# A change to a kernel

A Trainium2 kernel in raw Bass for eight cores. Each change is traced through the code before it is run; then its result is given, and at the end why.

## The inputs

From the reference program:

~~~python
D_MODEL = 1024
BATCH = 1
SEQ = 1024
DEPTH = 2
DEC_BATCH = 8
DEC_SEQ = 4
PAST_LEN = 512
PAGE_SIZE = 128
N_A_LAYERS = DEPTH // 2
N_B_LAYERS = DEPTH - N_A_LAYERS
SSM_GROUP = 16
SSM_GROUPS = D_MODEL // SSM_GROUP
SSM_STATE = 64
DT_MIN = 0.001
DT_MAX = 0.1
N_HEADS = 8
HEAD_DIM = D_MODEL // (2 * N_HEADS)
V_DIM = 2 * HEAD_DIM
Q_DIM = N_HEADS * 2 * HEAD_DIM
KV_DIM = Q_DIM + N_HEADS * V_DIM
D_FF = 4 * D_MODEL
NUM_BUCKETS = 32
MAX_DISTANCE = 128
Q_BLOCK = 128
N_MOD = 6
ALPHA = (2.0 * DEPTH) ** 0.25
BETA = (8.0 * DEPTH) ** -0.25
LN_EPS = 1e-5
NEG_INF = -1e30
kernel_name = "yoco_s5_diffattn_decoder_step"
~~~

The reference program's inputs, by name, type and shape, before any split over the cores:

~~~text
x_prompt: float32 [1, 1024, 1024]
x_sample: float32 [8, 4, 1024]
state_ssm_re: float32 [1, 8, 64, 64]
state_ssm_im: float32 [1, 8, 64, 64]
cache_k: float32 [40, 128, 8, 2, 64]
cache_v: float32 [40, 128, 8, 128]
page_table: int32 [8, 4]
c_prompt: float32 [1, 1024]
c_sample: float32 [8, 1024]
rel_bias: float32 [32, 8]
w_ada: float32 [2, 1024, 6144]
b_ada: float32 [2, 6144]
ln_g: float32 [2, 2, 1024]
ln_b: float32 [2, 2, 1024]
ssm_lam_re: float32 [1, 64, 64]
ssm_lam_im: float32 [1, 64, 64]
ssm_log_dt: float32 [1, 64]
ssm_b_re: float32 [1, 64, 64, 16]
ssm_b_im: float32 [1, 64, 64, 16]
ssm_c_re: float32 [1, 64, 16, 64]
ssm_c_im: float32 [1, 64, 16, 64]
ssm_d: float32 [1, 1024]
ssm_w_glu_a: float32 [1, 1024, 1024]
ssm_w_glu_b: float32 [1, 1024, 1024]
w_ada_kv: float32 [1024, 2048]
b_ada_kv: float32 [2048]
w_kv: float32 [1024, 2048]
attn_w_q: float32 [1, 1024, 1024]
attn_lam: float32 [1, 4, 64]
attn_subln_g: float32 [1, 128]
attn_w_o: float32 [1, 1024, 1024]
mlp_w1: float32 [2, 1024, 4096]
mlp_w2: float32 [2, 4096, 1024]
~~~

## The kernel

This version passes the check below. Parts that the changes do not touch are left out, as marked.

~~~python
import math
from contextlib import ExitStack, contextmanager
import numpy as np
import concourse.bass as bass
from concourse import mybir
F32 = mybir.dt.float32
F32R = mybir.dt.float32r
I32 = mybir.dt.int32
ALU = mybir.AluOpType
ACT = mybir.ActivationFunctionType
P = 128
D = 1024
KT = D // P
# ... lines 14 to 18 left out
OWN = SEQ // NCORES
OT = OWN + NS
NCH = 3
CH = NT // NCH
LASTP = SEQ - 2 * CH
NC2 = 1 + NB
G, GC, NP = 64, 16, 64
# ... lines 26 to 33 left out
RING = 12
TW = OWN + ST
# ... lines 36 to 40 left out
WC = 256
NSL = D // WC
ADAS, ADA_SLOTS = 3, (NMOD - 2) * (D // WC)
# ... lines 44 to 49 left out
class Chain:
    def __init__(self, eng, sem):
        self.eng, self.sem, self.n, self.base = eng, sem, 0, 0
# ... lines 53 to 56 left out
    def turn(self, i, per_turn, before=0):
# ... lines 58 to 77 left out
def constants():
    ident = np.eye(P, dtype=np.float32)
# ... lines 80 to 90 left out
    return {"c_line": line, "c_comp": comp.reshape(P, 2), "c_ident": ident, "c_select": select.reshape(P, GB * P),
            "c_comb": comb.reshape(P, H * ST), "c_bucket": bucket_onehot()}
def params_block(nc, a, m):
    MAG = 12582912.0
    with ExitStack() as c:
        sb = lambda n, s, d=F32: c.enter_context(nc.sbuf_tensor(n, s, d, side="right"))
# ... lines 97 to 112 left out
        signal = c.enter_context(semaphores(nc))
        S = lambda n: signal(n)
# ... lines 115 to 120 left out
        blk = c.enter_context(nc.Block())
# ... lines 122 to 136 left out
        for half, (x, y) in enumerate((("ssm_c_re", "ssm_c_im"), ("ssm_c_im", "ssm_c_re"))):
            dst = (crow, crowx)[half]
            for k, src in enumerate((x, y)):
                tables.append((dst[:, :, k * NP:(k + 1) * NP],
                               a[src][0].rearrange("(t g) h p -> (g h) t p", g=GB)))
        for half, (x, y) in enumerate((("state_ssm_re", "state_ssm_im"), ("state_ssm_im", "state_ssm_re"))):
            dst = (hrow, hrowx)[half]
            for k, src in enumerate((x, y)):
                tables.append((dst[:, k * NP:(k + 1) * NP], a[src][0, 0]))
        n_tables = len(tables)
        @blk.sync
        def _(sp):
            for out, src in ((cond[0:1, :], a["c_prompt"]), (cond[1:NC2, :], a["c_sample"]), (m.ident[:], a["c_ident"])):
# ... lines 150 to 155 left out
            for s in range(2 * NSL):
                sp.dma_start(m.wada[:, s], first[:, :, s * WC:(s + 1) * WC]).then_inc(ada_in[s], 16)
# ... lines 158 to 166 left out
        def _(pool):
            for n, (dst, value) in enumerate(((m.ones[:], 1.0 / D), (m.eps[:], LN_EPS),
                                              (relx[32:33, :], NEG))):
                pool.memset(dst, value).then_inc(relx_set, 1)
# ... lines 171 to 182 left out
            pool.tensor_tensor(m.dskipd[:], m.ident[0:GC, 0:GC].rearrange("h (o j) -> h o j", o=1).to_broadcast([GC, G, GC]),
                               m.dskip[:].rearrange("h (g o) -> h g o", o=1).to_broadcast([GC, G, GC]), ALU.mult)
        @blk.scalar
        def _(act):
# ... lines 187 to 191 left out
            for s in range(2 * NSL):
                act.wait_ge(row_done, s + 1)
                act.copy(m.arows[:, s // NSL, (s % NSL) * WC:(s % NSL + 1) * WC], m.ps[0:NC2, s % 4, 0:WC]).then_inc(rows_out, 1)
            act.wait_ge(b_turned, 2)
            act.copy(m.bat[:], m.ps[:, 6, 0:112]).then_inc(b_out, 1)
            act.copy(m.lnt[:], m.ps[:, 7, 0:65]).then_inc(b_out, 1)
# ... lines 198 to 203 left out
            for j in range(2):
                act.copy(m.spread[:, j, :].rearrange("p (t g) -> p t g", g=GB),
                         m.ps[:, 6, 0:GB * 16].rearrange("p (g j t) -> p j t g", g=GB, j=2)[:, j]).then_inc(spread_out, 1)
            act.copy(xst[:], m.ps[:, 5, 0:KT * ST].rearrange("p (k t) -> p k t", t=ST)).then_inc(spread_out, 1)
            act.wait_ge(turned_out, 5)
            for n in range(L):
                act.copy(m.ptr[:, n, :], m.pt[:, L - 1 - n, :])
                act.copy(m.ptr[:, L + n, :], m.pt[:, IMP + L - 1 - n, :])
        @blk.vector
        def _(v):
# ... lines 214 to 283 left out
            for _ in range(3):
# ... lines 285 to 298 left out
            lo, hi = slice(0, NP), slice(NP, P)
            for half in (lo, hi):
# ... lines 301 to 304 left out
            ts(rows[:, IMP:IMP + NPOW, lo], ai[:], -1.0, None, ALU.mult)
            v.tensor_copy(rows[:, IMP:IMP + NPOW, hi], ai[:])
            v.tensor_copy(rows[:, ROTS:ROTS + NROT, lo], rs[:])
            ts(rows[:, ROTS:ROTS + NROT, hi], rs[:], -1.0, None, ALU.mult)
            ts(rows[:, EIS, lo], t(2), -1.0, None, ALU.mult)
            ch(v.tensor_copy(rows[:, EIS, hi], t(2)))
# ... lines 311 to 315 left out
            def out(dst, src):
# ... lines 317 to 319 left out
                v.tensor_copy(dst, src).then_inc(turned_out, 1)
# ... lines 321 to 347 left out
        def _(pe):
            pe.wait_ge(sct_ready, 1)
            for k in range(KT):
                q = pe.transpose(m.ps[:, 5, k * NC2:(k + 1) * NC2], cond[:, k * P:(k + 1) * P], m.ident[0:NC2, 0:NC2])
            q.then_inc(sct_turned, 1)
            pe.wait_ge(sct_ready, 2)
            for s in range(2 * NSL):
# ... lines 355 to 357 left out
                for k in range(KT):
                    q = pe.matmul(m.ps[0:NC2, s % 4, 0:WC], m.sct[:, k, :], m.wada[:, s, k, :], start=(k == 0), stop=(k == KT - 1))
# ... lines 360 to 362 left out
            pe.transpose(m.ps[:, 6, 0:112], brows1[:], m.ident[0:112, 0:112]).then_inc(b_turned, 1)
            pe.transpose(m.ps[:, 7, 0:65], brows2[:], m.ident[0:65, 0:65]).then_inc(b_turned, 1)
            pe.wait_ge(b_out, 2)
            for j in range(2):
                for t in range(KT):
                    q = pe.matmul(m.ps[:, 7, (j * KT + t) * NC2:(j * KT + t + 1) * NC2], m.arows[:, j, t * P:(t + 1) * P],
                                  m.ident[0:NC2, 0:NC2], start=True, stop=True)
            q.then_inc(mod_turned, 1)
            pe.wait_ge(xs_in, 16)
            for k in range(KT):
                pe.transpose(m.ps[:, 5, k * ST:(k + 1) * ST], xrow[:, k * P:(k + 1) * P], m.ident[0:ST, 0:ST])
# ... lines 374 to 379 left out
            idg = m.ident[0:G, 0:G]
# ... lines 381 to 397 left out
            for first, src, free in ((0, crow, 7), (3, crowx, 10)):
                pe.wait_ge(turned_out, free)
                for j in range(2):
                    for t in range(4):
                        q = pe.transpose(m.ps[:, first + j, t * P:(t + 1) * P], src[:, 4 * j + t, :], m.ident[:])
# ... lines 403 to 406 left out
def ada_slot(a, n):
    layer, first = divmod(2 * D + n * WC, 6 * D)
    w = a["w_ada"][layer] if layer < 2 else a["w_ada_kv"]
    return w.rearrange("(k p) n -> p k n", p=P)[:, :, first:first + WC]
def ssm_block(nc, a, m):
    with ExitStack() as c:
        sb = lambda n, s, d=F32: c.enter_context(nc.sbuf_tensor(n, s, d, side="right"))
        signal = c.enter_context(semaphores(nc))
        S = lambda n: signal(n)
        NU = NCK + NB
        xnat = sb("xnat", [P, L, P])
        wada = sb("wada2", [P, ADAS, KT, WC])
# ... lines 419 to 426 left out
        arow = low[2 * GC:2 * GC + NC2, 0:4 * WC].rearrange("b (j n) -> b j n", j=2)
# ... lines 428 to 432 left out
        before = sb("before", [P, GB, NCK + 1])
# ... lines 434 to 447 left out
        blk = c.enter_context(nc.Block())
        UNITS = ADA_PER // 2
        row_bank = lambda unit: 3 if unit % UNITS == 1 else 7
# ... lines 451 to 454 left out
        def _(sp):
# ... lines 456 to 473 left out
            for n in range(ADAS):
                load_ada(n)
            sp.wait_ge(zero_ready, len(zeros))
            for i in range(KT):
                load_samples(i)
                if i + 1 < KT:
                    load_x(i + 1)
                load_ada(i * ADA_PER + ADAS)
                sp.wait_ge(kb_ready, i + 1)
                for s in range(L):
                    sp.dma_start(tz[s * GC:(s + 1) * GC, :, :],
# ... lines 485 to 490 stand in the diff
                sp.dma_start(a[f"o_ssm_{re}_prompt"][0, 0], sout[0][:, cols]).then_inc(m.stored, 16)
                sp.dma_start(a[f"o_ssm_{re}_sample"][0, 0], sout[1][:, cols]).then_inc(m.stored, 16)
        @blk.gpsimd
        def _(pool):
            ch = Chain(pool, pool_chain)
            for n, (dst, value) in enumerate(zeros):
                pool.memset(dst, value).then_inc(zero_ready, 1)
                pool.wait_ge(zero_ready, n + 1)
            PER = 3 * NROT
            for i in range(0, KT):
                ch.turn(i, PER)
# ... lines 502 to 516 left out
        def _(act):
            act.wait_ge(zero_ready, len(zeros))
            def regroup(i):
                act.wait_ge(x_in, i * 16 + 16)
                act.copy(xg.rearrange("c g (t h) -> c g t h", h=GC),
                         xnat[:].rearrange("c t (g h) -> c g t h", h=GC)).then_inc(regrouped, 1)
            def keep_row(unit):
# ... lines 524 to 526 left out
                act.copy(arow[:, unit % 2], m.ps[0:NC2, row_bank(unit), :]).then_inc(arow_ready, 1)
                act.wait_ge(arow_ready, unit + 1)
                act.dma_start(a["s_mod"][:, unit * 2 * WC:(unit + 1) * 2 * WC], arow[:, unit % 2]).then_inc(arow_out[unit % 2], 16)
            def turn(i, s, last):
# ... lines 531 to 537 left out
                act.copy(w[:], m.ps[:, 4:6, :].rearrange("p u (g q) -> p (u g) q", q=P)).then_inc(w_out, 1)
                if not last:
# ... lines 540 to 550 left out
                act.copy(m.hhi[:, bass.ds(i, 1), 0:SEQ].rearrange("p o (c t) -> p (o t) c", t=L),
                         m.ps[:, 0:2, :].rearrange("p u (t c) -> p (u t) c", c=NCK))
                act.copy(m.hhi[:, bass.ds(i, 1), SEQ:SEQ + ST].rearrange("p o (b t) -> p (o t) b", t=ST),
# ... lines 554 to 559 left out
        def _(pe):
# ... lines 561 to 563 left out
            def ada(n):
                unit = n // 2
                if n % 2 == 0 and unit >= 1 and row_bank(unit) == 7:
                    pe.wait_ge(arow_ready, unit if unit % UNITS == 0 else unit - 1)
                pe.wait_ge(ada_in[n % ADAS], 16 * (n // ADAS + 1))
                for k in range(KT):
                    q = pe.matmul(m.ps[0:NC2, row_bank(unit), (n % 2) * WC:(n % 2 + 1) * WC], m.sct[:, k, :], wada[:, n % ADAS, k, :],
                                  start=(k == 0), stop=(k == KT - 1))
                q.then_inc(ada_used, 1)
            def turn(i, s, last):
# ... lines 574 to 577 left out
                for g in range(GB):
                    q = pe.transpose(bank(2, g), xg[:, g, :], m.ident[:])
# ... lines 580 to 584 left out
                for g in range(GB):
                    q = pe.transpose(bank(4, g), wt[:, g, :, :], m.ident[:])
# ... lines 587 to 619 left out
                for t in range(L):
                    pe.transpose(bank(0, t), gy[:, t, :], m.ident[:])
                for t in range(ST):
                    q = pe.transpose(m.ps[:, 6, t * NB:(t + 1) * NB], gys[:, t, :], m.ident[0:NB, 0:NB])
# ... lines 624 to 626 left out
            pe.transpose(m.ps[0:G, 0, 0:P], last_state[:], m.ident[:]).then_inc(st_done, 1)
            for b in range(NB):
                q = pe.transpose(m.ps[0:G, 1 + b // 4, (b % 4) * P:(b % 4 + 1) * P], ss[:, b, :], m.ident[:])
            q.then_inc(st_done, 1)
        @blk.vector
        def _(v):
# ... lines 633 to 655 left out
            def turn(i, s, last):
# ... lines 657 to 692 left out
                if not last:
                    generate(i + 1, 1 - s)
                v.wait_ge(g_hi, i + 1)
                for dst, src in (
                    (lambda x: x[:, bass.ds(i, 1), 0:SEQ].rearrange("p o (c t) -> p (o t) c", t=L),
                     m.ps[:, 0:2, :].rearrange("p u (t c) -> p (u t) c", c=NCK)),
                    (lambda x: x[:, bass.ds(i, 1), SEQ:SEQ + ST].rearrange("p o (b t) -> p (o t) b", t=ST),
                     m.ps[:, 6, 0:ST].rearrange("p (t b) -> p t b", b=NB))):
                    q = tt(dst(m.hlo), src, dst(m.hhi).bitcast(F32), ALU.subtract)
                q.then_inc(g_lo, 1)
            generate(0, 0)
            first, PER = ch.n, 12
            turns(v, turn)
            assert ch.n == PER - first, ch.n
            v.wait_ge(st_done, 1)
            v.tensor_copy(sout[0], m.ps[0:G, 0, 0:P]).then_inc(st_copied, 1)
# ... lines 709 to 719 stand in the diff
            sp.wait_ge(free or self.lo_ready, count or n - 1)
        for dst, src in pieces:
            sp.dma_start(dst, src).then_inc(self.landed[n % 2], 16)
    def landed_by(self, n):
        glu = min(n, KT - 2 + n % 2)
        return 32 * (glu // 2 + 1) + 16 * (n // 2 - glu // 2)
    def cut_hi(self, act, n, done=None, count=None, slot=None):
        slot = n if slot is None else slot
# ... lines 728 to 738 stand in the diff
    def wait_cut(self, pe, n):
        pe.wait_ge(self.lo_ready, n + 1)
    def parts(self, n, k):
        return tuple(x[:, n % 2].rearrange("p (k n) -> p k n", k=k) for x in (self.hi, self.lo))
def three_pass(pe, out, lhs, rhs, first, last):
    pe.matmul(out, lhs[0], rhs[0], start=first, stop=False)
    pe.matmul(out, lhs[1], rhs[0], start=False, stop=False)
    return pe.matmul(out, lhs[0], rhs[1], start=False, stop=last)
def chunk(n):
    return slice(n * CH, (n + 1) * CH)
def gated_add(v, ch, m, src, gate, tile, n, free, tmp):
    w = LASTP if n == NCH - 1 else CH
    gp, gs = (m.modt[:, tile + gate * KT, b:b + 1] for b in range(NC2))
    xt = m.x[:, tile, :]
    if n == NCH - 1:
        ch(v.tensor_tensor(tmp, src[:, w:CH], gs.to_broadcast([P, NS]), ALU.mult))
# ... lines 755 to 762 stand in the diff
    def __init__(self, S, name, n, pool_tiles):
        self.n, self.pool_tiles = n, pool_tiles
        (self.mean_done, self.centred, self.squared, self.var_done, self.std_ready, self.scaled, self.samples_ready,
         self.h_ready, self.hi_ready, self.pool_low, self.dve_low) = (S(f"{name}_{step}") for step in (
             "mean", "centred", "squared", "var", "std", "scaled", "samples", "h", "hi", "pool_low", "dve_low"))
    def work(self, m, i):
        return m.kt[:, :, chunk(i)]
    def mean(self, pe, m, i, summed, count):
        pe.wait_ge(summed, count)
        if i >= 1:
            pe.wait_ge(self.centred, i)
# ... lines 774 to 792 left out
    def scale(self, v, ch, m, i):
# ... lines 794 to 797 left out
        if i == NCH - 1:
            v.wait_ge(self.scaled, NCH)
            coef = lambda x: x[:, self.n, :, 1:NC2].to_broadcast([P, KT, NS])
            dst = self.work(m, i)[:, :, LASTP:CH]
            ch(v.tensor_tensor(dst, m.x[:, :, SEQ:NT], coef(m.cs), ALU.mult))
            v.tensor_tensor(dst, dst, coef(m.cb), ALU.add).then_inc(self.samples_ready, 1)
    def modulate(self, act, m, i):
# ... lines 805 to 814 left out
        act.copy(m.hhi[:, :, chunk(i)], work).then_inc(self.hi_ready, 1)
    def low(self, engine, m, i, tiles, done):
        engine.wait_ge(self.hi_ready, i + 1)
        engine.tensor_tensor(m.hlo[:, tiles, chunk(i)], self.work(m, i)[:, tiles], m.hhi[:, tiles, chunk(i)].bitcast(F32),
# ... lines 819 to 850 left out
def modulate(v, ch, m, dst, n, tiles=slice(0, KT)):
    parts = ((0, slice(0, OWN)), (1, slice(OWN, TW)))
    wide = lambda x, b, w: x[:, n, tiles, b:b + 1].to_broadcast([P, tiles.stop - tiles.start, w])
    for b, cols in parts:
        q = v.tensor_tensor(dst[:, tiles, cols], m.xo[:, tiles, cols], wide(m.cs, b, cols.stop - cols.start), ALU.mult)
    ch(q)
    for b, cols in parts:
        q = v.tensor_tensor(dst[:, tiles, cols], dst[:, tiles, cols], wide(m.cb, b, cols.stop - cols.start), ALU.add)
    return q
def first_layer_block(nc, a, m, st):
    with ExitStack() as c:
        signal = c.enter_context(semaphores(nc))
        S = lambda n: signal("f_" + n)
        tmp = c.enter_context(nc.sbuf_tensor("f_tmp", [P, NS], F32, side="right"))
        sig, prod = m.pair[:, 0:2], m.pair[:, 2:4]
        relu, sq = m.pair[:, 0:2], m.pair[:, 2:4]
        pair_done, sig_ready, pair_out, x_done, glu_sums = S("pair"), S("sig"), S("pair_out"), S("x_done"), S("glu_sums")
        up_done, down_done, relu_ready, bank_free, hid_hi, hid_lo, mlp_sums, gained = (
            S("up"), S("down"), S("relu"), S("free"), S("hid_hi"), S("hid_lo"), S("mlp_sums"), S("gained"))
        done, kv_free, half_added, values_in = S("done"), S("kv_free"), S("half"), S("values_in")
        turned, copied = S("turned"), S("copied")
        modulated, chain = S("modulated"), S("dve")
        norm0, norm1 = Norm(S, "n0", 0, 3), Norm(S, "n1", 1, 0)
        rows_turned, rows_copied, pads, arows_in, arows_turned, mods_read = (
            S("rows_turned"), S("rows_copied"), S("pads"), S("arows_in"), S("arows_turned"), S("mods_read"))
        LATE = (NMOD - 2) * KT
        xrows = m.kt[:].rearrange("p h t -> p (h t)")[:, 0:SEQ // P * D].rearrange("p (t f) -> p t f", f=D)
# ... lines 878 to 885 stand in the diff
        pairs = [(t, n) for t in range(KT - 2) for n in range(NCH)]
        pairs += [(t, n) for n in range(NCH) for t in range(KT - 2, KT)]
        glu_end = [max(p for p, (t, _) in enumerate(pairs) if t == tile) + 1 for tile in range(KT)]
        HK, TURNS, UP, DOWN = 4, DFF // (4 * P), 4 * NCH, KT * NCH
        TURN = UP + DOWN
        ups = [[(f, n) for f in range(HK) for n in range(NCH)] for _ in range(TURNS)]
        ups[0] = [(f, n) for n in range(NCH) for f in range(HK)]
        downs = [[(t, n) for t in range(KT) for n in range(NCH)] for _ in range(TURNS)]
        downs[-1] = [(t, n) for n in range(NCH) for t in range(KT)]
        W1, LAST = KT, TURNS - 1
        KV0 = W1 + 4 * TURNS
        khi, klo = m.kk[:, 0], m.kk[:, 1]
        up_end = lambda e, half: max(g for g, (f, _) in enumerate(ups[e]) if f // 2 == half) + 1
        last_a = max(g for g, (t, _) in enumerate(downs[-1]) if t < KT // 2) + 1
        TT, KS, QS, TPS = SEQ // P + 1, D // WC, D // WC, WC // P
        order = [("k", s) for s in range(KS)] + [(what, s) for s in range(KS) for what in ("q", "v")]
        SLOTS = len(order)
        place = {x: n for n, x in enumerate(order)}
        cut_of = {n: KV0 + sum(what != "q" for what, _ in order[:n]) for n, (what, _) in enumerate(order) if what != "q"}
        groups = [(n, "k", t, ck) for ck in range(NCH) for n in range(2) for t in range(TPS)]
        groups += [(n, what, t, ck) for n, (what, _) in enumerate(order) if n >= 2
                   for ck in range(NCH if what == "k" else 1) for t in range(TT if what == "v" else TPS)]
        end = [max(g for g, x in enumerate(groups) if x[0] == n) + 1 for n in range(SLOTS)]
        first_q = groups.index((place["q", 0], "q", 0, 0))
        rows = m.v[:, TT - 1, :]
        cols = lambda w: w.rearrange("(k p) n -> p k n", p=P)
# ... lines 912 to 918 stand in the diff
                    parts, src = KT, w1[:, :, e * HK * P + j * WC:e * HK * P + (j + 1) * WC]
                else:
                    parts, src = HK, w2[:, e * HK:(e + 1) * HK, (j - 2) * 512:(j - 1) * 512]
            else:
# ... lines 923 to 932 stand in the diff
                    for b in range(NC2):
                        sp.dma_start(arows[:, b, :], a["s_mod"][b].rearrange("(r f) -> r f", f=P)).then_inc(arows_in, 16)
                    st.load(sp, 1, pieces(1))
            def load_projection(n):
                before = n - 2
                if before < 0:
                    st.load(sp, KV0 + n, pieces(KV0 + n))
                elif order[before][0] == "q":
                    st.load(sp, KV0 + n, pieces(KV0 + n), done, end[before])
                else:
                    st.load(sp, KV0 + n, pieces(KV0 + n), st.lo_ready, cut_of[before] + 1)
            for n in range(2, KV0):
                st.load(sp, n, pieces(n))
# ... lines 946 to 961 left out
        def _(pool):
# ... lines 963 to 969 left out
                    pool.tensor_tensor(m.xsum[:, chunk(n)], m.xsum[:, chunk(n)], m.x[:, t, chunk(n)], ALU.add).then_inc(summed, 1)
            def add_glu(first, last):
                for p in range(first, last):
                    add_up(pairs, p, x_done, p + 1, glu_sums)
            def add_mlp(first, last):
                for g in range(first, last):
                    add_up(downs[-1], g, bank_free, LAST * TURN + UP + g + 1, mlp_sums)
            def hidden_low(e, first, last):
                for g in range(first, last):
                    f, n = ups[e][g]
                    pool.wait_ge(hid_hi, e * UP + g + 1)
# ... lines 981 to 986 stand in the diff
                st.cut_lo(pool, t + 2)
            add_glu(18, 22)
            norm0.low_pool(pool, m, 0)
            st.cut_lo(pool, W1)
            add_glu(22, 24)
            st.cut_lo(pool, W1 + 1)
            norm0.low_pool(pool, m, 1)
            hidden_low(0, 0, 4)
            norm0.low_pool(pool, m, 2)
            for e in range(TURNS):
                if e > 0:
# ... lines 998 to 1006 left out
            st.cut_lo(pool, KV0)
            add_mlp(last_a, DOWN)
            for n in range(1, SLOTS):
                if n in cut_of:
                    st.cut_lo(pool, cut_of[n], KV0 + n)
        @blk.scalar
        def _(act):
            def sigmoid(p):
                act.wait_ge(pair_done, p + 1)
                if p >= 2:
                    act.wait_ge(pair_out, p - 1)
                act.activation(sig[:, p % 2], m.ps[:, 2 * (p % 3) + 1, 0:CH], ACT.Sigmoid).then_inc(sig_ready, 1)
            def squares(e, first, last):
                for g in range(first, last):
                    f, n = ups[e][g]
                    act.wait_ge(up_done, e * UP + g + 1)
                    act.activation(relu[:, g % 2], m.ps[:, g % 6, 0:CH], ACT.Relu).then_inc(relu_ready, 1)
                    act.wait_ge(bank_free, e * TURN + g + 1)
                    act.copy(khi[:, f, chunk(n)], sq[:, g % 2]).then_inc(hid_hi, 1)
            def keep_rows(first, last):
# ... lines 1027 to 1040 stand in the diff
            norm0.square(act, m, 0)
            sigmoid(21)
            norm0.deviation(act, m, 0)
            norm0.modulate(act, m, 0)
            st.cut_hi(act, W1, pair_done, glu_end[KT - 2])
            sigmoid(22)
            norm0.square(act, m, 1)
            sigmoid(23)
            st.cut_hi(act, W1 + 1, pair_done, glu_end[KT - 1])
            norm0.deviation(act, m, 1)
            norm0.modulate(act, m, 1)
            norm0.square(act, m, 2)
# ... lines 1053 to 1055 left out
            for e in range(TURNS):
                if e > 0:
                    st.cut_hi(act, W1 + 4 * e + 1, down_done, e * DOWN)
                half = up_end(e, 0)
                squares(e, 4 if e == 0 else 0, half)
                st.cut_hi(act, W1 + 4 * e + 2, up_done, e * UP + half)
                squares(e, half, UP)
                st.cut_hi(act, W1 + 4 * e + 3, up_done, (e + 1) * UP)
                if e < LAST:
                    st.cut_hi(act, W1 + 4 * e + 4, down_done, e * DOWN + DOWN // 2)
# ... lines 1066 to 1069 left out
            st.cut_hi(act, KV0, down_done, LAST * DOWN + last_a)
            norm1.deviation(act, m, 1)
            st.cut_hi(act, KV0 + 1, down_done, TURNS * DOWN)
# ... lines 1073 to 1077 left out
            for n in range(2, SLOTS):
                if n in cut_of:
                    st.cut_hi(act, cut_of[n], done, held_by[cut_of[n] - 2], KV0 + n)
        @blk.vector
        def _(v):
# ... lines 1083 to 1089 left out
            def hidden(e, first, last):
                for g in range(first, last):
# ... lines 1092 to 1096 left out
            def add(e, first, last):
                for g in range(first, last):
# ... lines 1099 to 1101 left out
            def keep(first, last):
                for g in range(first, last):
# ... lines 1104 to 1113 left out
                    elif what == "v":
                        if s == 0 and t == TT - 1:
                            v.wait_ge(m.stored, 64 + 32)
                        q = v.tensor_copy(m.v[:, t, s * WC:(s + 1) * WC], m.ps[:, g % 6, 0:WC])
# ... lines 1118 to 1126 left out
            for n in range(NCH):
                v.wait_ge(rows_copied, tiles_for[n])
# ... lines 1129 to 1172 left out
            norm1.low_dve(v, m, 2)
            ch(v.tensor_copy(m.xo[:], m.x[:, :, NT - OT:NT]))
            coef = lambda o: m.lna[:, o + KT:o + 2 * KT].rearrange("p (k o) -> p k o", o=1).to_broadcast([P, KT, OT])
            ch(v.tensor_tensor(m.xo[:], m.xo[:], coef(0), ALU.mult))
            ch(v.tensor_tensor(m.xo[:], m.xo[:], coef(32), ALU.add))
            modulate(v, ch, m, m.oh, 3).then_inc(modulated, 1)
            keep(4, len(groups))
        @blk.tensor
        def _(pe):
            halves = lambda x: [x[:, h * KT * P:(h + 1) * KT * P].rearrange("p (k n) -> p k n", n=P) for h in range(2)]
            def glu_half(p, j):
                t, n = pairs[p]
# ... lines 1185 to 1192 stand in the diff
                                   [x[:, k, chunk(n)] for x in (m.hhi, m.hlo)], k == 0, k == KT - 1)
                if j == 1:
                    q.then_inc(pair_done, 1)
            def glu(p):
                for j in range(2):
                    glu_half(p, j)
            def bank(e, g):
                if e * TURN + g >= 6:
                    pe.wait_ge(bank_free, e * TURN + g - 5)
                else:
                    pe.wait_ge(pair_out, len(pairs) - 2 + g // 2)
                return m.ps[:, g % 6, 0:CH]
            def up(e, first, last):
                for g in range(first, last):
# ... lines 1207 to 1210 left out
                    w = st.parts(W1 + 4 * e + f // 2, KT)
# ... lines 1212 to 1216 left out
            def down(e, first, last):
                for g in range(first, last):
                    t, n = downs[e][g]
                    st.wait_cut(pe, W1 + 4 * e + 2 + t // 4)
                    w = st.parts(W1 + 4 * e + 2 + t // 4, HK)
# ... lines 1222 to 1228 left out
            def turn_keys(n, first):
                for h in range(H):
                    q = pe.transpose(m.ps[0:n, 6 + h // 4, (h % 4) * P:(h % 4 + 1) * P], m.kt[:, h, first:first + n], m.ident[:])
                q.then_inc(turned, 1)
            def project(first, last):
                for g in range(first, last):
                    n, what, t, ck = groups[g]
                    if g == first_q:
                        pe.wait_ge(kv_free, end[KS - 1])
                        turn_keys(P, SEQ - P)
                        pe.wait_ge(copied, 1)
                        turn_keys(ST, SEQ)
# ... lines 1241 to 1247 stand in the diff
                    if what == "k" and n == 0 and t == 0:
                        norm1.wait_input(pe, ck)
                    if g >= 6:
                        pe.wait_ge(kv_free, g - 5)
                    else:
                        pe.wait_ge(bank_free, TURNS * TURN + g - 5)
                    start = t * P if t < TT - 1 else NT - P
                    cols_ = slice(t * P, (t + 1) * P)
                    for k in range(KT):
                        x = (m.hhi, m.hlo)
                        ends = k == 0, k == KT - 1
                        if what == "k":
                            q = three_pass(pe, m.ps[:, g % 6, 0:CH], [y[:, k, cols_] for y in w], [y[:, k, chunk(ck)] for y in x], *ends)
                        elif what == "v":
                            q = three_pass(pe, m.ps[:, g % 6, 0:WC], [y[:, k, start:start + P] for y in x], [y[:, k, :] for y in w], *ends)
                        else:
                            q = pe.matmul(m.ps[:, g % 6, 0:TW], w[:, k, cols_], m.oh[:, k, 0:TW], start=ends[0], stop=ends[1])
                    q.then_inc(done, 1)
# ... lines 1266 to 1291 stand in the diff
            norm0.mean(pe, m, 0, glu_sums, pairs.index((KT - 1, 0)) + 1)
            glu(21)
            norm0.variance(pe, m, 0)
            glu(22)
            norm0.mean(pe, m, 1, glu_sums, pairs.index((KT - 1, 1)) + 1)
            glu(23)
            norm0.variance(pe, m, 1)
            up(0, 0, 1)
            norm0.mean(pe, m, 2, glu_sums, len(pairs))
            up(0, 1, 4)
            norm0.variance(pe, m, 2)
# ... lines 1303 to 1325 left out
def attention_block(nc, a, m):
    with ExitStack() as c:
        sb = lambda n, s, d=F32: c.enter_context(nc.sbuf_tensor("t_" + n, s, d, side="right"))
        signal = c.enter_context(semaphores(nc))
        S = lambda n: signal("t_" + n)
# ... lines 1331 to 1360 left out
        blk = c.enter_context(nc.Block())
# ... lines 1362 to 1371 left out
        def _(sp):
# ... lines 1373 to 1380 left out
            for dst, src in once:
                sp.dma_start(dst, src).then_inc(once_in, 16)
            for h in range(1, H):
                load_bias(h)
            sp.dma_start(m.wo0[:].rearrange("p (k n) -> p k n", k=KT),
                         a["attn_w_o"][0].rearrange("(k p) n -> p k n", p=P)[:, :, 0:WC]).then_inc(wo_in, 16)
            sp.wait_ge(wo_in, 16)
        @blk.gpsimd
        def _(pool):
            for n, (dst, value) in enumerate(((pastb[:], 0.0), (newb[:], 0.0), (qbd[:], 0.0), (m.o[:, :, OWN + ST:OT], 0.0))):
                pool.memset(dst, value).then_inc(zeroed, 1)
# ... lines 1392 to 1409 left out
        def _(act):
            act.wait_ge(zeroed, 2)
            for dst, src in tables:
                act.dma_start(dst, src).then_inc(tables_in, 16)
# ... lines 1414 to 1421 left out
            def keep_pages(h):
                act.wait_ge(ktp_done, h + 1)
                act.copy(ktp[:, h, :], m.ps[:, 6, :]).then_inc(ktp_out, 1)
            exps(0)
            exps(1)
            for h in range(H):
# ... lines 1428 to 1430 left out
                act.copy(wt[:, h % 2].rearrange("p t q -> p (t q)"),
# ... lines 1432 to 1442 left out
            act.copy(sv[:].rearrange("p b e -> p (b e)"), m.ps[:, 6, 256:512]).then_inc(pv_copied, 1)
        @blk.tensor
        def _(pe):
# ... lines 1446 to 1461 left out
            def turn_pages(h):
# ... lines 1463 to 1465 left out
                for g in range(NPG):
                    q = pe.transpose(m.ps[:, 6, g * P:(g + 1) * P], kp[:, g, h * P:(h + 1) * P], m.ident[:])
# ... lines 1468 to 1499 left out
            for h in range(H):
# ... lines 1501 to 1505 left out
                for t in range(KB):
                    q = pe.transpose(m.ps[:, 4 + t // 4, (t % 4) * P:(t % 4 + 1) * P], lg[h % LB][0][:, t * P:(t + 1) * P], m.ident[:])
# ... lines 1508 to 1522 left out
            for b in range(2):
                q = pe.transpose(m.ps[:, 6, b * P:(b + 1) * P], sv[:, b, :], m.ident[:])
            q.then_inc(pv_turned, 1)
        @blk.vector
        def _(v):
# ... lines 1528 to 1565 left out
            for half in range(2):
                part = slice(half * HD, (half + 1) * HD)
                dst = qbd[:].rearrange("p h (j x) -> p h j x", j=2)
                for j in range(2):
                    q = v.tensor_copy(dst[part, j::2, j, half * ST:(half + 1) * ST], m.q[part, j::2, OWN:OWN + ST])
# ... lines 1571 to 1601 left out
def layer_block(nc, a, m):
    with ExitStack() as c:
        sb = lambda n, s, d=F32: c.enter_context(nc.sbuf_tensor("e_" + n, s, d, side="right"))
        signal = c.enter_context(semaphores(nc))
        S = lambda n: signal("e_" + n)
        raw = sb("raw", [P, RING, KT * WC])
        FT = DFF // P
        TPS = WC // P
# ... lines 1610 to 1612 left out
        landed = [S(f"landed{i}") for i in range(RING)]
# ... lines 1614 to 1618 left out
        blk = c.enter_context(nc.Block())
        cols = lambda w: w.rearrange("(k p) n -> p k n", p=P)
        wo, w1, w2 = cols(a["attn_w_o"][0]), cols(a["mlp_w1"][1]), cols(a["mlp_w2"][1])
        slots = [(wo[:, :, n * WC:(n + 1) * WC], KT) for n in range(D // WC)]
        slots += [(w1[:, :, n * WC:(n + 1) * WC], KT) for n in range(DFF // WC)]
        KPS = KT * WC // D
        slots += [(w2[:, n * KPS:(n + 1) * KPS, :], KPS) for n in range(FT // KPS)]
        NWO, NUP = D // WC, DFF // WC
# ... lines 1627 to 1629 left out
        def _(pool):
# ... lines 1631 to 1634 left out
        def _(sp):
            for n, (src, k) in enumerate(slots):
# ... lines 1637 to 1641 left out
                sp.dma_start(raw[:, i % RING].rearrange("p (k n) -> p k n", k=k), src).then_inc(landed[i % RING], 16)
# ... lines 1643 to 1648 left out
        def _(act):
# ... lines 1650 to 1652 left out
            def norm(i):
                act.wait_ge(ready, 2 if i == 1 else 5)
                for tiles in HALVES:
                    act.activation(work[:, tiles], xo[:, tiles], ACT.Square).then_inc(squared, 1)
# ... lines 1657 to 1667 left out
        def _(v):
# ... lines 1669 to 1671 left out
            ch(v.tensor_copy(from_head[:], m.ident[0:H, 0:H].rearrange("h (j o) -> h j o", o=1).to_broadcast([H, H, P])))
# ... lines 1673 to 1691 left out
            def norm(i, n, last):
# ... lines 1693 to 1696 left out
                for tiles in HALVES:
                    ch(tt(xo[:, tiles], xo[:, tiles], wide(std[:, 1, :])[:, tiles], ALU.mult))
                    if not last:
                        modulate(v, ch, m, m.oh, n, tiles).then_inc(ready, 1)
                for k in range(KT):
                    q = ts(xo[:, k, :], xo[:, k, :], m.lna[:, n * KT + k:n * KT + k + 1],
                           m.lna[:, 32 + n * KT + k:32 + n * KT + k + 1], ALU.mult, ALU.add)
                    if last and k % (KT // 2) == KT // 2 - 1:
                        q.then_inc(y_ready, 1)
                if not last:
# ... lines 1707 to 1724 left out
        def _(pe):
# ... lines 1726 to 1734 left out
            def weights(n, k):
# ... lines 1736 to 1738 left out
                pe.wait_ge(landed[i % RING], 16 * (i // RING + 1))
                return raw[:, i % RING].rearrange("p (k n) -> p k n", k=k)
# ... lines 1741 to 1777 left out
            for k in range(KT):
                pe.wait_ge(y_ready, 1 + k // (KT // 2))
                q = pe.transpose(m.ps[:, 2 + k // 4, (k % 4) * P:(k % 4 + 1) * P], m.xo[:, k, 0:OWN], m.ident[:])
            q.then_inc(turned, 1)
            for k in range(KT):
                q = pe.transpose(m.ps[0:ST, 4 + k // 4, (k % 4) * P:(k % 4 + 1) * P], m.xo[:, k, OWN:OWN + ST], m.ident[:])
            q.then_inc(turned, 1)
class Mem:
    pass
def program(nc, a):
    with ExitStack() as c:
# ... lines 1789 to 1794 stand in the diff
        m.comb, m.valid = sb("comb", [P, H * ST]), sb("valid", [P, NCK])
        m.modt, m.bat = sb("modt", [P, NMOD * KT, NC2]), sb("bat", [P, NMOD * KT])
        m.lnt, m.lna = sb("lnt", [P, 65]), sb("lna", [P, 64])
        m.cs, m.cb = sb("cs", [P, 4, KT, NC2]), sb("cb", [P, 4, KT, NC2])
        with ExitStack() as held, ExitStack() as keys:
            with ExitStack() as ch:
                with ExitStack() as c1:
                    sb1 = lambda n, s, d=F32: c1.enter_context(nc.sbuf_tensor(n, s, d, side="right"))
                    m.select = sb1("select", [P, GB * P])
                    m.pt, m.ptr = sb1("pt", [P, NPT, G]), sb1("ptr", [P, 2 * L, G])
                    m.bst, m.bsw = sb1("bst", [P, G, GC]), sb1("bsw", [P, G, GC])
                    m.cst, m.csx = sb1("cst", [P, KT, P]), sb1("csx", [P, KT, P])
                    m.h0s, m.h0x = sb1("h0s", [P, NB, G]), sb1("h0x", [P, NB, G])
                    m.dskip, m.dskipd = sb1("dskip", [GC, G]), sb1("dskipd", [GC, G, GC])
                    m.sct = sb1("sct", [P, KT, NC2])
                    m.spread = sb1("spread", [P, 2, G])
                    with nc.sbuf_tensor("arows", [NC2, 2, D], F32, side="right") as m.arows:
# ... lines 1812 to 1819 stand in the diff
                m.q = m.pair[:].rearrange("p n t -> p (n t)")[:, 0:H * OT].rearrange("p (h t) -> p h t", t=OT)
                xv = sbh(keys, "xv", [P, (KT + 1) * NT])
                m.x = xv[:, 0:KT * NT].rearrange("p (k t) -> p k t", t=NT)
                m.xsum = xv[:, KT * NT:(KT + 1) * NT]
                m.v = xv[:, 0:(SEQ // P + 1) * D].rearrange("p (t f) -> p t f", f=D)
                m.kk = sbh(keys, "kk", [P, 2, H // 2, NT], F32R)
                m.kt = nc.alloc_sbuf_tensor_at("kt", [P, H, NT], F32, offset=nc.sbuf_top)
                m.tail = sbh(keys, "tail", [P, D])
                m.vn = m.tail[0:ST]
                first_layer_block(nc, a, m, st)
            m.o = m.q
            m.wo0 = held.enter_context(nc.sbuf_tensor("wo0", [P, KT * WC], F32))
# ... lines 1832 to 1853 left out
    own.update(c_valid=valid, c_keymask=keymask)
    return {name + "_in": np.ascontiguousarray(x) for name, x in own.items()}
def kernel(**inputs):
# ... lines 1857 to 1871 left out
    r = _run(nc, maps, core_ids=list(range(NCORES))).results
    out = []
    for name, _ in _OUTS:
        parts = [x["out_" + name] for x in r]
        if name.startswith("ssm") and name.endswith("prompt"):
            out.append(parts[-1])
        else:
            out.append(np.concatenate(parts, axis=0 if name == "y_sample" or name in ("k_sample", "v_sample") else 1))
    return tuple(out)
~~~

## The check

Each version is built for the chip and then run in the instruction-level simulator with its race detector on. The run must end, and the outputs must be finite and agree with the reference within bounds. A version can fail by a data race, a semaphore race, a deadlock, NaN or inf, wrong values, a read of memory that it has not written, or a refusal by the build. The simulator fills memory that was never written with NaN and refuses most reads of bytes that still belong to an earlier tile.

## Change 1, to the kernel above

~~~diff
--- before.py
+++ after.py
@@ -485,6 +485,8 @@
                                  kb[:, :, (L - 1 - s) * GC:(L - 1 - s) * GC + P]).then_inc(tz_in, 16)
                 for n in range(1, ADA_PER):
                     load_ada(i * ADA_PER + ADAS + n)
+            for dst, src in glu_halves(a, m.wraw0[:], 0):
+                sp.dma_start(dst, src).then_inc(m.landed0, 16)
             sp.wait_ge(st_copied, 2)
             for half, re in ((0, "re"), (1, "im")):
                 cols = slice(half * NP, (half + 1) * NP)
@@ -709,11 +711,11 @@
             v.wait_ge(st_done, 2)
             v.tensor_copy(sout[1], m.ps[0:G, 1, 0:P]).then_inc(st_copied, 1)
 class Stream:
-    def __init__(self, nc, c, name):
-        sb = lambda n, d=F32: c.enter_context(nc.sbuf_tensor(f"{name}_{n}", [P, 2, KT * WC], d))
-        self.raw, self.hi, self.lo = sb("wraw"), sb("whi", F32R), sb("wlo", F32R)
+    def __init__(self, nc, c, name, first, first_landed):
+        sb = lambda n, d=F32, s=(P, 2, KT * WC): c.enter_context(nc.sbuf_tensor(f"{name}_{n}", list(s), d))
+        self.raw, self.hi, self.lo = (first[:], sb("wraw1", F32, (P, KT * WC))[:]), sb("whi", F32R), sb("wlo", F32R)
         signal = c.enter_context(semaphores(nc))
-        self.landed = [signal(f"{name}_landed0"), signal(f"{name}_landed1")]
+        self.landed = [first_landed, signal(f"{name}_landed1")]
         self.hi_ready, self.lo_ready = signal(f"{name}_hi_ready"), signal(f"{name}_lo_ready")
     def load(self, sp, n, pieces, free=None, count=None):
         if n >= 2:
@@ -728,11 +730,11 @@
         act.wait_ge(self.landed[slot % 2], self.landed_by(slot))
         if done is not None:
             act.wait_ge(done, count)
-        act.copy(self.hi[:, n % 2], self.raw[:, slot % 2]).then_inc(self.hi_ready, 1)
+        act.copy(self.hi[:, n % 2], self.raw[slot % 2]).then_inc(self.hi_ready, 1)
     def cut_lo(self, pool, n, slot=None):
         slot = n if slot is None else slot
         pool.wait_ge(self.hi_ready, n + 1)
-        pool.tensor_tensor(self.lo[:, n % 2], self.raw[:, slot % 2], self.hi[:, n % 2].bitcast(F32),
+        pool.tensor_tensor(self.lo[:, n % 2], self.raw[slot % 2], self.hi[:, n % 2].bitcast(F32),
                            ALU.subtract).then_inc(self.lo_ready, 1)
     def wait_landed(self, pe, slot):
         pe.wait_ge(self.landed[slot % 2], self.landed_by(slot))
@@ -755,8 +757,8 @@
         ch(v.tensor_tensor(xt[:, SEQ:NT], xt[:, SEQ:NT], tmp, ALU.add))
     v.scalar_tensor_tensor(xt[:, n * CH:n * CH + w], src[:, 0:w], gp, xt[:, n * CH:n * CH + w],
                            ALU.mult, ALU.add).then_inc(free, 1)
-def glu_halves(a, st, t):
-    view = st.raw[:, t % 2].rearrange("p (h k n) -> p h k n", h=2, n=P)
+def glu_halves(a, raw, t):
+    view = raw.rearrange("p (h k n) -> p h k n", h=2, n=P)
     return [(view[:, h], w[0].rearrange("(k p) n -> p k n", p=P)[:, :, t * P:(t + 1) * P])
             for h, w in enumerate((a["ssm_w_glu_a"], a["ssm_w_glu_b"]))]
 class Norm:
@@ -878,8 +880,6 @@
         tiles = [(m.xsum[0:ST, 0:D], a["x_sample"].rearrange("b t f -> (b t) f"), SEQ, ST)]
         tiles += [(xrows[:, t, :], a["x_prompt"][0, t * P:(t + 1) * P, :], t * P, P) for t in range(SEQ // P)]
         row_in = [S(f"row_in{t}") for t in range(len(tiles))]
-        BEFORE = 4
-        row_bank = lambda t: 2 + 2 * (t % 3) if t < BEFORE else 6
         tiles_for = [1 + -(-min(SEQ, (n + 1) * CH) // P) for n in range(NCH)]
         arows = m.tail[0:LATE, 0:NC2 * P].rearrange("r (b f) -> r b f", b=NC2)
         blk = c.enter_context(nc.Block())
@@ -912,7 +912,7 @@
         w1, w2, wk, wq = cols(a["mlp_w1"][0]), cols(a["mlp_w2"][0]), cols(a["w_kv"]), cols(a["attn_w_q"][0])
         def pieces(n):
             if n < W1:
-                return glu_halves(a, st, n)
+                return glu_halves(a, st.raw[n % 2], n)
             if n < KV0:
                 e, j = divmod(n - W1, 4)
                 if j < 2:
@@ -923,10 +923,9 @@
                 what, s = order[n - KV0]
                 s += KS * (what == "v")
                 parts, src = KT, (wq if what == "q" else wk)[:, :, s * WC:(s + 1) * WC]
-            return [(st.raw[:, n % 2].rearrange("p (k n) -> p k n", k=parts), src)]
+            return [(st.raw[n % 2].rearrange("p (k n) -> p k n", k=parts), src)]
         @blk.sync
         def _(sp):
-            st.load(sp, 0, pieces(0))
             for t, (dst, src, _, _) in enumerate(tiles):
                 sp.dma_start(dst, src).then_inc(row_in[t], 16)
                 if t == 3:
@@ -981,6 +980,7 @@
                     pool.tensor_tensor(klo[:, f, chunk(n)], sq[:, g % 2], khi[:, f, chunk(n)].bitcast(F32),
                                        ALU.subtract).then_inc(hid_lo, 1)
             pool.memset(m.x[:, :, SEQ + ST:NT], 0.0).then_inc(pads, 1)
+            pool.wait_ge(st.lo_ready, 1)
             st.cut_lo(pool, 1)
             for t in range(KT - 2):
                 add_glu(t * NCH, (t + 1) * NCH)
@@ -1027,14 +1027,18 @@
                 for t in range(first, last):
                     _, _, start, n = tiles[t]
                     act.wait_ge(rows_turned, t + 1)
-                    act.mul(m.x[:, :, start:start + n], m.ps[:, row_bank(t):row_bank(t) + 2, :].rearrange("p u (k q) -> p (u k) q", q=P)[:, :, 0:n],
+                    act.mul(m.x[:, :, start:start + n], m.ps[:, 6:8, :].rearrange("p u (k q) -> p (u k) q", q=P)[:, :, 0:n],
                             ALPHA).then_inc(rows_copied, 1)
-            keep_rows(0, 2)
             st.cut_hi(act, 0)
-            keep_rows(2, 5)
             st.cut_hi(act, 1)
-            keep_rows(5, len(tiles))
-            for p in range(21):
+            sigmoid(0)
+            keep_rows(0, 3)
+            sigmoid(1)
+            keep_rows(3, 7)
+            sigmoid(2)
+            st.cut_hi(act, 2, pair_done, glu_end[0])
+            keep_rows(7, len(tiles))
+            for p in range(3, 21):
                 sigmoid(p)
                 if p + 1 in glu_end:
                     st.cut_hi(act, pairs[p][0] + 2, pair_done, p + 1)
@@ -1185,8 +1189,6 @@
                 st.wait_cut(pe, t)
                 if p >= 3:
                     pe.wait_ge(pair_out, p - 2)
-                elif p >= 1:
-                    pe.wait_ge(rows_copied, BEFORE)
                 hi, lo = halves(st.hi[:, t % 2]), halves(st.lo[:, t % 2])
                 for k in range(KT):
                     q = three_pass(pe, m.ps[:, 2 * (p % 3) + j, 0:CH], (hi[j][:, k], lo[j][:, k]),
@@ -1241,7 +1243,7 @@
                         pe.wait_ge(modulated, 1)
                     if what == "q":
                         st.wait_landed(pe, KV0 + n)
-                        w = st.raw[:, (KV0 + n) % 2].rearrange("p (k n) -> p k n", k=KT)
+                        w = st.raw[(KV0 + n) % 2].rearrange("p (k n) -> p k n", k=KT)
                     else:
                         st.wait_cut(pe, cut_of[n])
                         w = st.parts(cut_of[n], KT)
@@ -1266,26 +1268,30 @@
             def turn_row(t):
                 src, _, _, n = tiles[t]
                 pe.wait_ge(row_in[t], 16)
-                if t >= BEFORE - 1:
-                    pe.wait_ge(rows_copied, t if t >= BEFORE else t - 2)
-                b = row_bank(t)
+                if t >= 1:
+                    pe.wait_ge(rows_copied, t)
                 for k in range(KT):
-                    q = pe.transpose(m.ps[:, b + k // 4, (k % 4) * P:(k % 4) * P + n], src[:, k * P:(k + 1) * P], m.ident[0:n, 0:n])
+                    q = pe.transpose(m.ps[:, 6 + k // 4, (k % 4) * P:(k % 4) * P + n], src[:, k * P:(k + 1) * P], m.ident[0:n, 0:n])
                 q.then_inc(rows_turned, 1)
-            for t in range(BEFORE):
-                turn_row(t)
-            glu_half(0, 0)
-            pe.wait_ge(rows_copied, BEFORE)
+            def turn_rows(first, last):
+                for t in range(first, last):
+                    turn_row(t)
+            glu(0)
             pe.wait_ge(arows_in, 16 * NC2)
             for b in range(NC2):
                 q = pe.transpose(m.ps[:, 7, b * LATE:(b + 1) * LATE], arows[:, b, :], m.ident[0:LATE, 0:LATE])
             q.then_inc(arows_turned, 1)
-            glu_half(0, 1)
+            glu_half(1, 0)
             pe.wait_ge(mods_read, 1)
-            for t in range(BEFORE, len(tiles)):
-                turn_row(t)
-                p, j = divmod(t - BEFORE + 2, 2)
-                glu_half(p, j)
+            turn_rows(0, 3)
+            glu_half(1, 1)
+            turn_rows(3, 5)
+            glu_half(2, 0)
+            turn_rows(5, 7)
+            glu_half(2, 1)
+            turn_rows(7, 8)
+            glu_half(3, 0)
+            turn_rows(8, len(tiles))
             glu_half(3, 1)
             for p in range(4, 21):
                 glu(p)
@@ -1789,6 +1795,7 @@
         sb = lambda n, s, d=F32: c.enter_context(nc.sbuf_tensor(n, s, d))
         m = Mem()
         m.stored = c.enter_context(nc.semaphore("outputs_stored"))
+        m.landed0 = c.enter_context(nc.semaphore("first_landed0"))
         m.ps = c.enter_context(nc.psum_tensor("ps", [P, 8, 512], F32))
         m.ident, m.ones = sb("ident", [P, P]), sb("ones", [P, P])
         m.eps = sb("eps", [P, 1])
@@ -1812,8 +1819,9 @@
                         with nc.sbuf_tensor("wada", [P, 2 * NSL, KT, WC], F32, side="right") as m.wada:
                             params_block(nc, a, m)
                     m.hhi, m.hlo = (ch.enter_context(nc.sbuf_tensor(n, [P, KT, NT], F32R)) for n in ("hhi", "hlo"))
+                    m.wraw0 = ch.enter_context(nc.sbuf_tensor("wraw0", [P, KT * WC], F32))
                     ssm_block(nc, a, m)
-                st = Stream(nc, ch, "first")
+                st = Stream(nc, ch, "first", m.wraw0, m.landed0)
                 sbh = lambda stack, n, s, d=F32: stack.enter_context(nc.sbuf_tensor(n, s, d, side="right"))
                 m.xo, m.oh = sbh(held, "xo", [P, KT, OT]), sbh(held, "oh", [P, KT, OT])
                 m.pair = sbh(held, "pair", [P, 4, CH])
~~~

### Trace

1. Hunks in order.
- ssm SP: two DMAs into `m.wraw0`, each +16 on `m.landed0`, before `sp.wait_ge(st_copied, 2)`.
- `Stream.__init__`: `raw` becomes a pair (`first[:]`, a new `wraw1`); `landed[0]` is passed in.
- `cut_hi`, `cut_lo`: `raw[:, slot % 2]` becomes `raw[slot % 2]`.
- `glu_halves`: takes the raw AP itself.
- first layer: `BEFORE` and `row_bank` removed; `pieces` uses the new indexing; SP loses `st.load(sp, 0, ...)`.
- Pool: `pool.wait_ge(st.lo_ready, 1)` before `cut_lo(pool, 1)`.
- ACT: new order of `cut_hi`, `sigmoid`, `keep_rows`; rows read from banks 6 and 7.
- `glu_half`: the wait on `rows_copied` for p = 1, 2 goes.
- `project`: new raw indexing.
- PE: rows turn in banks 6 and 7, interleaved with pairs 1 to 3.
- `program`: semaphore `first_landed0` and tensor `wraw0`.

2. Shapes. Two conditioning columns and `CH - LASTP = NS` fit NT = 1032, CH = 344, LASTP = 336. `wraw0` is [128, 8*256] = 2048 floats. `"p (h k n)"` with h=2, n=128 gives k=8, matching `(k p) n` over 1024 rows. With `parts` = KT, n is 256; with HK = 4, n is 512. Both come to 2048. Each element of `self.raw` is an AP because both carry `[:]`, so `rearrange` and `copy` get [P, 2048] operands. The default shape in the lambda keeps `whi` and `wlo` at [P, 2, 2048]. Closed.

3. Space in the first layer. Before: one `wraw` of 16384 bytes per partition. After: two of 8192, on the same left side after `hhi` and `hlo`. The left total is unchanged, and `m.kt` at `offset=nc.sbuf_top` sits at the same place. In the ssm block 8192 more bytes are live beside `hhi` and `hlo` (33024 each), `wada2` (24576) and the tables. Most of the other ssm tensors are in lines left out, so this total cannot be formed; it remains a risk.

4. Does the early DMA hit live bytes? `wraw0` is entered after `params_block(nc, a, m)` returns and after `wada` and `arows` are released. The ssm tensors are on the right side, a different allocation. The stack `ch` keeps `wraw0` alive into `first_layer_block`, which follows on the same stack. Nobody else names those bytes in the ssm block. SP issues the DMAs after its last `load_ada`, with no new wait, so no cycle arises there.

5. Does the completion survive the block? `m.landed0` is entered in `program` beside `m.stored`, outside the ssm block's `semaphores(nc)`. The name `first_landed0` is no longer made in `Stream`. The reader, `cut_hi(act, 0)`, waits `landed_by(0)`: glu = min(0, 6) = 0, giving 32*1 + 0 = 32. The increments are 16 + 16. Per the Trainium skill's DMA page, only the full count means the data has landed, and 32 needs both. Load 2 adds 32 more only after `lo_ready >= 1`, hence after cut 0, which needed the 32. `landed_by(2)` = 64. Closed.

6. `lo_ready` with two writers. Pool's first cut is 1, so cut 0 belongs to an engine whose line is left out. In the old code `hi_ready` reached 2 only after `keep_rows(2, 5)`, row 4 was turned only after `glu_half(0, 0)`, and that needed `wait_cut(pe, 0)`. So cut 0 preceded cut 1. The new ACT does `cut_hi(0)` and `cut_hi(1)` back to back, which breaks that chain. Can Pool's increment for cut 1 meet the wait for cut 0? No: `pool.wait_ge(st.lo_ready, 1)` stands before `st.cut_lo(pool, 1)`, and value 1 can then come only from cut 0. The `pads` increment comes before this wait, so a reader of `pads` is not held.

7. Could the engine of cut 0 wait on something now issued later? Old PE ran `glu_half(0, 0)` before the arows transposes, so cut 0 could not wait for `arows_turned`. It could have followed a wait on the first four rows, but the visible `rows_copied` loop on DVE begins after the left-out lines 1118 to 1126. Those lines cannot be inspected; nothing printed places a row wait before cut 0.

8. PSUM banks. Pairs: 0 = (0,0), 1 = (0,1), 2 = (0,2), 3 = (1,0). Pair p uses banks 2*(p%3) and the next: 0/1, 2/3, 4/5, 0/1. Rows use only 6/7. So the removed wait for p = 1, 2 protected banks 2 to 5 that rows no longer touch. Row t ≥ 1 waits `rows_copied >= t`, so ACT has finished reading 6/7. Row 0 follows `mods_read >= 1`, so the arows transposes in bank 7 have been read. The PSUM page's rule, that two engines may not be in one bank × quadrant together, is met in 6/7. `glu_half(3, 0)` writes bank 0 after `pair_out >= 1`.

9. Trip by hand through the waits.
- ACT: cuts 0 and 1, then `sigmoid(0)` on `pair_done` 1. PE gives it from `glu(0)` once `lo_ready` is 1.
- PE: arows, `glu_half(1, 0)`, then `mods_read`, then rows 0 to 2. ACT `keep_rows(0, 3)` frees each.
- PE `glu_half(1, 1)` gives `pair_done` 2; ACT `sigmoid(1)`, then rows 3 to 6. PE turns 3 and 4, runs `glu_half(2, 0)` without a row wait, then turns 5 and 6 on `rows_copied` 5 and 6.
- `sigmoid(2)` needs `pair_done` 3 and `pair_out` 1. `tiles_for` is 4, 7, 9, so chunk 0 of the DVE loop needs four rows; seven are there.

10. Does DVE wait for all nine rows before pair 0? If the loop `v.wait_ge(rows_copied, tiles_for[n])` ran to n = 2 first, `sigmoid(2)` would hold rows 7 and 8 for ever. The body (lines 1129 on) is left out. The per-chunk counts match pairs 0, 1, 2, each on one chunk, so a pair inside each trip is the natural content. This remains an assumption, not a closed proof.

11. Continuing on that reading. `cut_hi(act, 2, pair_done, glu_end[0])`: glu_end[0] = 3, and `landed_by(2)` = 64 comes from load 2, gated by `lo_ready >= 1`. PE turns row 7 (`rows_copied` 7) and does `glu_half(3, 0)` with `lo_ready >= 2` and `pair_out >= 1`. It turns row 8 on `rows_copied` 8, supplied by `keep_rows(7, 9)`, then does `glu_half(3, 1)`. `sigmoid(3)` waits `pair_out` 2; pair 1 needs seven rows, present. Pair 2 needs nine, copied before `sigmoid(3)`. No cycle.

12. Is a cut lost or doubled? The old loop at p = 2 made cut 2. The new loop starts at 3, and p = 5 gives cut 3. `hi[0]` is overwritten after `pair_done` 3, and pair 0 already waited for cut 0, so both readers of `hi[0]` are done. The `keep_rows` ranges 0-3, 3-7, 7-9 cover nine tiles; the PE ranges 0-3, 3-5, 5-7, 7-8, 8-9 do too. Both halves of pairs 0 to 3 appear once, and pair 4 follows.

13. Staging. Tile 0 sits in `m.xsum[0:ST, 0:D]`. Pool's glu sums wait on `x_done`; pair 0's x update needs four copied rows, so the sample row has been turned before. Norm's later use of PSUM waits for glu sums of tile 7, beyond pair 2 and all nine rows. Closed.

14. Weighing. The riskiest new access is the ssm-time DMA into `wraw0`, closed by the full count of 32 on a semaphore that outlives both blocks. The lost implicit order of the two cuts is restored by the Pool wait. What stays open is the 8 KiB in the ssm block (a build refusal) and, less likely, the unseen DVE loop (a deadlock). No printed line shows a fault, so a pass is forecast.

Verdict before the run: it passes the check (chance of passing: 83 in 100).

### Result

The version passed the check. It also gave the right result on a Trainium2 chip.

## Why change 1 passed

A near version failed with a semaphore race:

~~~text
SemaphoreRace: Pool (I-3693) increments semaphore 104:first_lo_ready from 1 to 2 and is not ordered after PE (I-6153)'s wait for it >= 1, which can be met by DVE (I-4833) (incremented it to 1) and also by this update: on hardware the wait may pass after either.
~~~

From that version to this one:

~~~diff
--- before.py
+++ after.py
@@ -981,4 +981,5 @@
                                        ALU.subtract).then_inc(hid_lo, 1)
             pool.memset(m.x[:, :, SEQ + ST:NT], 0.0).then_inc(pads, 1)
+            pool.wait_ge(st.lo_ready, 1)
             st.cut_lo(pool, 1)
             for t in range(KT - 2):
~~~

The easiest place to break is `first_lo_ready`, which two engines raise: the message names DVE for the increment to 1 and Pool for the one from 1 to 2. In `glu_half`, `st.wait_cut(pe, t)` for t = 0 waits for `lo_ready` >= 1 and must mean that cut 0 is done.

Before the change an indirect chain kept this. ACT made `cut_hi(act, 1)` after `keep_rows(2, 5)`. That needed row 4 turned, and PE turned row 4 only after `glu_half(0, 0)`, hence after its wait for cut 0. Pool's cut 1 waits for `hi_ready` 2, so it came later.

The change puts `st.cut_hi(act, 0)` and `st.cut_hi(act, 1)` back to back and removes the chain. Without the Pool wait, Pool's increment can arrive first and meet PE's wait, so PE may read `lo` slot 0 before DVE has written it. The near version's message reports this race. The rule comes from the message: a wait must not be one that different, unordered increments can meet.

`pool.wait_ge(st.lo_ready, 1)` before `st.cut_lo(pool, 1)` fixes the order, since the value 1 can then come only from DVE's cut. The rows in banks 6 and 7 are kept apart by `pe.wait_ge(rows_copied, t)` and `pe.wait_ge(mods_read, 1)`.

The trace in hindsight. The forecast was right, and step 6 decided it: it found the two writers of `lo_ready`, the old chain and the Pool line that replaces it. The near version's message confirms it and names DVE as the other writer. Step 3 could not form the space sum in the ssm block; the build settles that the 8192 bytes fit. Steps 7 and 10 rested on left-out DVE lines; the run ended, so neither the cut 0 placement nor the `rows_copied` loop deadlocks. The chip result is a separate observation, also right.

To carry over. When a change reorders cuts or moves row copies between them, and two engines raise one semaphore, check whether the old order of their increments came from the removed interleaving, and whether the second engine now waits for the first one's count.
